# A change to a kernel

A Trainium2 kernel in Tile. Each change is traced through the code before it is run; then its result is given, and at the end why.

## The inputs

From the reference program:

~~~python
D_MODEL = 1024
BATCH = 1
SEQ = 128
DEPTH = 1
DEC_BATCH = 1
DEC_SEQ = 1024
PAST_LEN = 128
GRID_W = 64
HEAD_DIM = 64
WIDTH_A = D_MODEL // 2
N_HEADS_A = WIDTH_A // HEAD_DIM
WIN_R = 8
WIN_C = 16
WIDTH_B = D_MODEL // 4
N_GROUPS_B = 4
GROUP_B = WIDTH_B // N_GROUPS_B
WIDTH_C = D_MODEL // 4
POOL_WINDOWS = (2, 4, 8, 16)
GROUP_C = WIDTH_C // len(POOL_WINDOWS)
Q_BLOCK = 128
EPS = 1e-6
NEG_INF = -1e30
BASE_W = 4 * WIDTH_A + 2 * WIDTH_B + 2 * WIDTH_C
IN_WIDTH = BASE_W + 3 * D_MODEL
SPLIT_POINTS = (WIDTH_A, 2 * WIDTH_A, 3 * WIDTH_A, 4 * WIDTH_A,
                4 * WIDTH_A + WIDTH_B, 4 * WIDTH_A + 2 * WIDTH_B,
                4 * WIDTH_A + 2 * WIDTH_B + WIDTH_C, BASE_W,
                BASE_W + D_MODEL, BASE_W + 2 * D_MODEL)
kernel_name = 'hybrid_natten_fnet_pool_diffusion_step'
_drawn_inputs = setup_inputs
def setup_inputs(seed: int = 0) -> dict:
    key = jax.random.key(seed)
    ks = jax.random.split(key, 20)
    def nrm(k, shape, s):
        return jax.random.normal(k, shape, jnp.float32) * s
    return {
        'x_prompt': nrm(ks[0], (BATCH, SEQ, D_MODEL), 1.0),
        'x_sample': nrm(ks[1], (DEC_BATCH, DEC_SEQ, D_MODEL), 1.0),
        'cache_k': nrm(ks[2], (DEC_BATCH, DEPTH, N_HEADS_A, PAST_LEN, HEAD_DIM), 1.0),
        'cache_v': nrm(ks[3], (DEC_BATCH, DEPTH, N_HEADS_A, PAST_LEN, HEAD_DIM), 1.0),
        'c': nrm(ks[4], (DEC_BATCH, D_MODEL), 1.0),
        'c_ctx': nrm(ks[5], (D_MODEL,), 1.0),
        'norm_g': 1.0 + nrm(ks[6], (DEPTH, D_MODEL), 0.02),
        'w_ada': nrm(ks[7], (DEPTH, D_MODEL, 3 * D_MODEL), 0.5 * D_MODEL ** -0.5),
        'b_ada': nrm(ks[8], (DEPTH, 3 * D_MODEL), 0.01),
        'w_in': nrm(ks[9], (DEPTH, D_MODEL, IN_WIDTH), D_MODEL ** -0.5),
        'q_norm_g': 1.0 + nrm(ks[10], (DEPTH, HEAD_DIM), 0.02),
        'k_norm_g': 1.0 + nrm(ks[11], (DEPTH, HEAD_DIM), 0.02),
        'rpb': nrm(ks[12], (DEPTH, N_HEADS_A, 2 * WIN_R - 1, 2 * WIN_C - 1), 0.1),
        'w_fnet': nrm(ks[13], (DEPTH, WIDTH_B, WIDTH_B), WIDTH_B ** -0.5),
        'w_pool': nrm(ks[14], (DEPTH, len(POOL_WINDOWS), GROUP_C, GROUP_C), GROUP_C ** -0.5),
        'pool_scale': 1.0 + nrm(ks[15], (DEPTH, WIDTH_C), 0.02),
        'p_a': nrm(ks[16], (DEPTH, WIDTH_A, D_MODEL), WIDTH_A ** -0.5),
        'p_b': nrm(ks[17], (DEPTH, WIDTH_B, D_MODEL), WIDTH_B ** -0.5),
        'p_c': nrm(ks[18], (DEPTH, WIDTH_C, D_MODEL), WIDTH_C ** -0.5),
        'w_o': nrm(ks[19], (DEPTH, D_MODEL, D_MODEL), D_MODEL ** -0.5),
    }
def setup_inputs(seed=0):
    import zlib
    import numpy as np
    out = dict(_drawn_inputs(seed))
    spreads = {}
    factors = {'cache_k': 8.0,
     'cache_v': 7.521,
     'norm_g': 2.832,
     'b_ada': 4.419,
     'q_norm_g': 8.0,
     'k_norm_g': 2.739,
     'rpb': 8.0,
     'pool_scale': 8.0}
    for name, (base, spread) in spreads.items():
        noise = np.random.default_rng([zlib.crc32(name.encode()), seed]).standard_normal(out[name].shape)
        drawn = base * np.exp(spread * noise) if base else spread * noise
        out[name] = __import__('jax').numpy.asarray(drawn.astype(out[name].dtype))
    for name, factor in factors.items():
        out[name] = (out[name] * factor).astype(out[name].dtype)
    return out
~~~

## The kernel

This version passes the check below. Parts that the changes do not touch are left out, as marked.

~~~python
from contextlib import ExitStack
import ml_dtypes
import numpy as np
import concourse.bass as bass
import concourse.tile as tile
from concourse import mybir
from concourse.masks import make_identity
from concourse._compat import with_exitstack
F32 = mybir.dt.float32
F32R = mybir.dt.float32r
F16 = mybir.dt.float16
BF16 = mybir.dt.bfloat16
# ... lines 13 to 15 left out
AX = mybir.AxisListType
P = 128
D = 1024
KT = 8
NS = 1024
NT = 1152
CH = 384
EPS = 1e-6
KC0 = (0, 8, 24, 32)
CTYPE = (0, 1, 1, 2)
# ... lines 26 to 33 left out
def mixer_layer(ctx: ExitStack, tc: tile.TileContext, xs, xp, smalls, qgrow, kgrow, bgate, wss, wgate, w1, w3, pw, wo,
                kctx, vctx, rpbp, wfnet, wpool, masks, dftch, dce, dco, dso, dse, dpr, poolw, pooledge,
                y_prompt, y_sample, new_k, new_v):
    nc = tc.nc
    V, S, G, T = nc.vector, nc.scalar, nc.gpsimd, nc.tensor
    pers = ctx.enter_context(tc.tile_pool(name="pers", bufs=1))
# ... lines 40 to 50 stand in the diff
        hi = olp.tile([P, 512], F32R, tag="oh", name=f"oh_{name}", bufs=3)
        lo = olp.tile([P, 512], F32R, tag="ol", name=f"ol_{name}", bufs=3)
        V.tensor_copy(hi[:, :n], raw[:, :n])
        V.tensor_tensor(lo[:, :n], raw[:, :n], hi[:, :n].bitcast(F32), op=ALU.subtract)
        return hi, lo
# ... lines 56 to 74 stand in the diff
        V.tensor_tensor(sc_[:, 1:2], sc_[:, 0:1], shs, op=ALU.mult)
        V.reciprocal(sc_[:, 1:2], sc_[:, 1:2])
    def split16(hi, lo, raw, sc_):
        S.activation(hi, raw, AF.Copy, scale=sc_[:, 0:1])
        V.scalar_tensor_tensor(lo, raw, sc_[:, 0:1], hi, op0=ALU.mult, op1=ALU.subtract)
    def prep(pieces, name):
        unit = {"w": []}
        raws = []
        for i, src in enumerate(pieces):
            n = src.shape[-1]
            raw = wp.tile([P, WU], F32, tag="wr", name=f"wr_{name}{i}", bufs=NR)
# ... lines 86 to 96 stand in the diff
        for i, raw in enumerate(raws):
            n = raw.shape[-1]
            hi = wp.tile([P, WU], F16, tag="wh", name=f"wh_{name}{i}", bufs=8)
            lo = wp.tile([P, WU], F16, tag="wl", name=f"wl_{name}{i}", bufs=8)
# ... lines 101 to 107 left out
    def run(g, n=99):
        r = None
        for _ in range(n):
            x = next(g, None)
            if x is None:
                break
            r = x
        return r
    def mm3(out, lh, ll, rh, rl, first, last):
        T.matmul(out, lh, rh, start=first, stop=False)
        T.matmul(out, lh, rl, start=False, stop=False)
        T.matmul(out, ll, rh, start=False, stop=last)
    ident = pers.tile([P, P], F32, name="ident")
# ... lines 121 to 125 left out
    onesp = pers.tile([P, P], F32, name="onesp")
# ... lines 127 to 131 left out
    mhalf = pers.tile([P, 4], F32, name="mhalf")
    G.memset(mhalf, -0.5)
    col = pers.tile([P, 44], F32, name="col")
    sil = pers.tile([P, KT, 32], F32, name="sil")
# ... lines 136 to 141 left out
    ks_ = pers.tile([P, 8], F32, name="ks_")
    kb_ = pers.tile([P, 8], F32, name="kb_")
    with tc.tile_pool(name="hp", bufs=1, side="right") as hp:
        hh, hl = [], []
        for i in range(2):
            hh.append(hp.tile([P, 4, NT], F16, name=f"hh{i}"))
            hl.append(hp.tile([P, 4, NT], F16, name=f"hl{i}"))
# ... lines 149 to 156 left out
        munits = {}
        def m_load(i):
            if i < len(MORDER):
                munits[i] = prep_m(MORDER[i], f"m{i}")
                run(munits[i], 1)
        def m_ahead(i, c):
            if c == -1 and i + 2 < 9:
                m_load(i + 2)
            if c == -1 and i == 8:
                m_load(10)
            if c == -1 and i > 8:
# ... lines 168 to 174 stand in the diff
        def m_chunk(pt, wus, c):
            for k in range(KT):
                m_step(pt, wus, c, k)
        with tc.tile_pool(name="qkv", bufs=1) as qkv:
            def p1_mm(pt, t, wu, k, first, last):
                a = slice(t * P, (t + 1) * P)
                hi, lo = wu["w"][k // 2]
                b = slice((k % 2) * CH, (k % 2) * CH + CH)
# ... lines 183 to 189 stand in the diff
                    V.tensor_tensor(g[:, 2 * i:2 * i + 2], row.unsqueeze(1).to_broadcast([P, 2, 64]),
                                    gs4[:, 2 * i:2 * i + 2].unsqueeze(2).to_broadcast([P, 2, 64]), op=ALU.mult)
                f = qkv.tile([P, 4], F32, tag="vf", name=f"vf{p}", bufs=3)
                i8, sv, un, scv = (f[:, i:i + 1] for i in range(4))
# ... lines 194 to 197 left out
                V.reciprocal(un, sv)
                V.tensor_tensor(un, un, inv, op=ALU.mult)
                V.reciprocal(scv, un)
# ... lines 201 to 250 stand in the diff
                nc.sync.dma_start(qgb, qgrow.to_broadcast([P, 64]))
                nc.sync.dma_start(kgb, kgrow.to_broadcast([P, 64]))
                wa = {}
                xt = {}
                def load_wa(i):
                    w = st.tile([P, 2, 512], F32, tag="wa", name=f"wa{i}", bufs=NWA)
                    nc.sync.dma_start(w, wss[i // 4][:, 2 * (i % 4):2 * (i % 4) + 2])
                    wa[i] = w
# ... lines 259 to 264 stand in the diff
                ex = st.tile([P, 16], F32, name="ex")
# ... lines 266 to 300 stand in the diff
                    if j == 0:
                        pas[b] = bank("p1", f"pa{b}")
                    pa = pas[b]
                    for q in range(2):
# ... lines 305 to 313 stand in the diff
                    pbv = pb[:, :8].rearrange("p (j c) -> p j c", c=2)
                    kk = slice(2 * b, 2 * b + 2)
                    bsh = col[:, 24 + 2 * b:26 + 2 * b].unsqueeze(2).to_broadcast([P, 2, 2])
                    bsc = col[:, 32 + 2 * b:34 + 2 * b].unsqueeze(2).to_broadcast([P, 2, 2])
                    ng = col[:, 16 + 2 * b:18 + 2 * b].unsqueeze(2).to_broadcast([P, 2, 2])
                    V.tensor_tensor(sh[:, kk, :], pbv[:, 0:2], bsh, op=ALU.add)
                    V.tensor_tensor(gs[:, kk, :], pbv[:, 2:4], bsc, op=ALU.add)
                    V.tensor_scalar(gs[:, kk, :], gs[:, kk, :], 1.0, None, op0=ALU.add)
                    V.tensor_tensor(gs[:, kk, :], gs[:, kk, :], ng, op=ALU.mult)
# ... lines 323 to 345 left out
                def h_full(k, eng):
                    for a, c in ((slice(0, NS), 1), (slice(NS, NT), 0)):
                        if eng is S:
                            S.activation(xT[:, k, a], xT[:, k, a], AF.Identity, bias=sh[:, k, c:c + 1], scale=gs[:, k, c:c + 1])
                        else:
                            V.tensor_scalar(xT[:, k, a], xT[:, k, a], gs[:, k, c:c + 1], sh[:, k, c:c + 1], op0=ALU.mult, op1=ALU.add)
                def make_h(k):
                    a = slice(0, NT)
                    S.activation(hk(hh, k, a), xT[:, k], AF.Copy, scale=shs)
                    V.scalar_tensor_tensor(hk(hl, k, a), xT[:, k], shs, hk(hh, k, a), op0=ALU.mult, op1=ALU.subtract)
                def v_scales(vall):
                    vm = st.tile([P, 4], F32, name="vm")
                    V.tensor_reduce(vm, vall, axis=AX.X, op=ALU.max, apply_absolute_value=True)
                    pv = bank("po", "pvm")
# ... lines 360 to 369 left out
                def head_scales(kall):
# ... lines 371 to 381 left out
                    V.tensor_scalar(kd, ident[:8, :8], gm[:, 0:1], None, op0=ALU.mult)
                    pks = bank("po", "pks")
                    T.matmul(pks[:, :8], ones8, kd, start=True, stop=True)
# ... lines 385 to 451 stand in the diff
                    src = bass.AP(tensor=rpbp.tensor, offset=(2 * p + hd) * 23 * 63,
                                  ap=[[63, 8], [1, 16], [1, 993]])
                    nc.sync.dma_start(g[:, :993], src)
                    c["gt"][hd] = g
                def pair_loads(c):
                    p = c["p"]
                    kr = at.tile([P, 2, P], F32, tag="kr", name=f"kr{p}", bufs=1)
                    nc.sync.dma_start(kr, kctx[p])
                    vr = at.tile([P, 3, 2, 64], F32, tag="vr", name=f"vr{p}", bufs=1)
                    nc.sync.dma_start(vr, vctx[p].rearrange("p (r h d) -> p r h d", r=3, h=2))
                    ka = at.tile([P, 2, 1280], F16, tag="ka", name=f"ka{p}", bufs=2)
# ... lines 463 to 490 stand in the diff
                            T.transpose(ov, t_cols(toks[4 * g + j], hd), id16)
                    z = at.tile([P, 2, 512], F16, tag="q", name=f"q{p}_{g}", bufs=4)
                    S.copy(z.rearrange("p a b -> p (a b)"), pq.rearrange("p a b -> p (a b)"))
# ... lines 494 to 497 left out
                def group_k(c, g):
                    p, toks = c["p"], c["toks"]
                    pk = bank("po", f"pk{p}_{g}", (P, 2, 512), F16)
# ... lines 501 to 511 left out
                def setup_prompt(c):
                    p, toks = c["p"], c["toks"]
                    pq = bank("po", f"pqp{p}", (P, 4, P), F16)
                    for i in range(4):
                        T.transpose(pq[:, i], t_cols(toks[8], i), id16)
                    z = at.tile([P, 4, P], F16, tag="pq", name=f"pqz{p}", bufs=2)
# ... lines 518 to 528 left out
                def bias_tile(c, p, hd, rb, ct):
                    key = (hd, rb, ct)
                    if key not in c["bias"]:
                        b = at.tile([P, 16, 32], F32, tag="bias", name=f"bias{p}_{hd}_{rb}_{ct}", bufs=3)
# ... lines 533 to 536 left out
                        c0 = GC0[ct]
# ... lines 538 to 546 left out
                def stage_a(it):
                    p, hd, rb, cb = it["p"], it["hd"], it["rb"], it["cb"]
# ... lines 549 to 552 left out
                    if rb == 2:
                        z, zb = c["pq"]
                        T.matmul(pS[:, :P], z[:, hd], z[:, 2 + hd], start=True, stop=False)
                        T.matmul(pS[:, :P], z[:, hd], zb[:, hd], start=False, stop=True)
# ... lines 557 to 563 stand in the diff
                        T.matmul(pS, c["q"][rb][:, hd, bs],
                                 kx[:, hd].rearrange("p (r c) -> p r c", c=64)[:, r0:r0 + 16, KC0[cb]:KC0[cb] + 32],
                                 start=(i == 0), stop=(i == 1))
# ... lines 567 to 572 left out
                def stage_b(it):
                    tag, n = it["tag"], it["n"]
                    e = it["sn"] if n == 512 else at.tile([P, 512], F32, tag="sn", name=f"e{tag}", bufs=3)
                    sm_ = at.tile([P, 1], F32, tag="sm", name=f"sm{tag}", bufs=3)
                    S.activation(e[:, :n], it["sn"], AF.Exp, bias=it["mn"], scale=-1.0, accum_out=sm_)
                    ri = at.tile([P, 1], F32, tag="ri", name=f"ri{tag}", bufs=4)
                    V.reciprocal(ri, sm_)
# ... lines 580 to 592 stand in the diff
                    key = (rb, cb)
                    if key not in c["yt"]:
                        c["yt"][key] = at.tile([P, P], F32, tag="yt", name=f"yt{p}_{rb}_{cb}", bufs=6)
                    yt = c["yt"][key]
                    po = bank("po", f"po{tag}")
                    nk = n // P
                    pairs = ((0, 0), (0, 1), (1, 0))
# ... lines 600 to 605 left out
                def stage_e(it):
                    c = it["c"]
                    p, hd, rb, cb = it["p"], it["hd"], it["rb"], it["cb"]
# ... lines 609 to 618 left out
                def u_tiles():
                    for i in range(4):
                        for c in range(3):
# ... lines 622 to 633 stand in the diff
                ORDER = [(0, 2, 0), (1, 2, 0), (0, 0, 0), (0, 1, 0), (1, 0, 0), (1, 1, 0),
                         (0, 0, 1), (0, 0, 2), (0, 1, 1), (0, 1, 2), (1, 0, 1), (1, 0, 2), (1, 1, 1), (1, 1, 2),
                         (0, 0, 3), (0, 1, 3), (1, 0, 3), (1, 1, 3)]
                NI = len(ORDER)
# ... lines 638 to 643 stand in the diff
                    nextw["g"] = prep_pair(p) if p < 4 else prep_m(MORDER[0], "m0")
                    run(nextw["g"], 1)
                def next_step():
# ... lines 647 to 649 left out
                def chain():
                    for p in range(5):
                        ev = {}
                        def at_(n, f, *a):
                            ev.setdefault(n, []).append((f, a))
# ... lines 655 to 693 stand in the diff
                            yield
                ch = chain()
# ... lines 696 to 707 stand in the diff
                        it = items[it]
                        if (j + 2) % NI == NI - 1 and it["p"] < 3:
                            load_bias(pairs[it["p"] + 1], 1)
                        it["c"] = pairs[it["p"]]
# ... lines 712 to 729 stand in the diff
        with ExitStack() as bctx:
            th, tl = [None] * 4, [None] * 4
# ... lines 732 to 743 left out
            with ExitStack() as cctx:
# ... lines 745 to 861 left out
                HALVES = dict(oe=(2, 256, dse, 256), ee=(3, 0, dce, 258), oo=(2, 256, dso, 256), eo=(2, 0, dco, 256))
# ... lines 863 to 882 left out
                def over_channels(name, fh, fl):
                    nl, w0 = HALVES[name][:2]
# ... lines 885 to 985 left out
            with tc.tile_pool(name="gp", bufs=1, **TW) as gp:
# ... lines 987 to 1039 left out
        w2 = w2ctx.enter_context(tc.tile_pool(name="w2", bufs=1, side="right", **TW))
# ... lines 1041 to 1059 left out
        HN = NT // 2
# ... lines 1061 to 1066 left out
        with tc.tile_pool(name="ta", bufs=1, side="right", **TW) as tp:
# ... lines 1068 to 1091 left out
            with tc.tile_pool(name="tt", bufs=1, **TW) as tt:
                def combos(k, q):
                    def f(z):
                        return z
# ... lines 1096 to 1132 left out
        gx = ctx.enter_context(tc.tile_pool(name="gx", bufs=1, **TW))
# ... lines 1134 to 1252 left out
    with tc.tile_pool(name="fo", bufs=1, side="right", **TW) as fo:
# ... lines 1254 to 1256 left out
        def m_load(m):
            parts = []
            if m < 6:
                src = gx.tile([P, HN + 64], F32, tag="mr", name=f"mr{m}", bufs=2)
                nc.sync.dma_start(src, m_d[m][:, 512:NT])
                m_split(m, 1, src, slice(0, HN + 64), slice(0, HN + 64))
            else:
                m_split(m, 1, last_m[m - 6, 0], slice(512, HN), slice(0, HN - 512))
                m_split(m, 1, last_m[m - 6, 1], slice(0, HN), slice(HN - 512, NT - 512))
# ... lines 1266 to 1294 left out
    for rb in range(2):
        for ct, cb in ((0, 0), (1, 1), (2, 3)):
# ... lines 1297 to 1324 left out
    pw_ = np.zeros((P, 2), f8)
# ... lines 1326 to 1334 left out
    return dict(masks=mask.reshape(P, -1).astype(ml_dtypes.bfloat16), dftch=dch.reshape(P, -1).astype(f), dce=dce.astype(f),
                dco=dco.astype(f), dso=dso.astype(f), dse=dse.astype(f), dpr=dpr.astype(f), poolw=pw_.astype(f),
                pooledge=pe.reshape(P, -1).astype(f))
# ... lines 1338 to 1361 left out
    vc = a["cache_v"][0, 0].reshape(4, 2, 4, 32, 64)
# ... lines 1363 to 1374 left out
def kernel(**inputs):
# ... lines 1376 to 1383 left out
    for name in _INS:
        a = _np.ascontiguousarray(laid[name])
        arrays[f"in_{name}_dram"] = a
        args.append(nc.dram_tensor(f"in_{name}_dram", a.shape, _mybir.dt.from_np(a.dtype), kind="ExternalInput").ap())
    for i, (shape, dtype) in enumerate(_OUTS):
        dt = _mybir.dt.from_np(_np.dtype(dtype))
        args.append(nc.dram_tensor(f"out_{i}_dram", shape, dt, kind="ExternalOutput").ap())
# ... lines 1391 to 1393 left out
    yp, ys, nk, nv = (r.results[0][f"out_{i}_dram"] for i in range(4))
    return (yp.reshape(1, 128, 1024), ys.reshape(1, 1024, 1024), nk.reshape(1, 1, 8, 128, 64), nv.reshape(1, 1, 8, 128, 64))
~~~

## The check

Each version is built for the chip and then run in the instruction-level simulator with its race detector on. The run must end, and the outputs must be finite and agree with the reference within bounds. A version can fail by a data race, a semaphore race, a deadlock, NaN or inf, wrong values, a read of memory that it has not written, or a refusal by the build. The simulator fills memory that was never written with NaN and refuses most reads of bytes that still belong to an earlier tile. Tile gives a tile its slot at its first write; tiles of one tag take their slots in the order in which the code first writes them, while other ready work may be reordered; a deadlock over slots is found when the kernel is built.

## Change 1, to the kernel above

~~~diff
--- before.py
+++ after.py
@@ -40,11 +40,17 @@
     wctx = ctx.enter_context(ExitStack())
     wp = wctx.enter_context(tc.tile_pool(name="wp", bufs=1))
     pctx = ctx.enter_context(ExitStack())
-    ps = pctx.enter_context(tc.tile_pool(name="ps", bufs=1, space=bass.MemoryType.PSUM))
     dr = ctx.enter_context(tc.tile_pool(name="dr", bufs=1, space=bass.MemoryType.DRAM))
-    BANKS = {"p1": 2, "s": 2, "pt": 2, "po": 2}
+    BANKS = {}
+    psum = {}
+    def banks(name, **counts):
+        pctx.close()
+        psum["pool"] = pctx.enter_context(tc.tile_pool(name=name, bufs=1, space=bass.MemoryType.PSUM, reuse_waits="tile"))
+        BANKS.clear()
+        BANKS.update(counts)
+    banks("psa", p1=3, s=2, pt=1, po=2)
     def bank(tag, name, shape=(P, 512), dt=F32):
-        return ps.tile(list(shape), dt, tag=tag, name=name, bufs=BANKS[tag])
+        return psum["pool"].tile(list(shape), dt, tag=tag, name=name, bufs=BANKS[tag])
     def load_unit(src, n, name):
         raw = wp.tile([P, WU], F32, tag="wr", name=f"or_{name}", bufs=NR)
         nc.sync.dma_start(raw[:, :n], src)
@@ -56,19 +62,23 @@
     def squares(pool, raws, name):
         ss = pool.tile([P, len(raws)], F32, tag="wss", name=f"wss_{name}", bufs=3)
         for i, r in enumerate(raws):
-            n = r.shape[-1]
-            jk = pool.tile([P, 1024], BF16, tag="wjk", name=f"wjk_{name}{i}", bufs=1)
-            S.activation(jk[:, :n], r, AF.Square, scale=1.0 / 16384, accum_out=ss[:, i:i + 1])
+            square(pool, ss, r, i, name)
         return ss
+    def square(pool, ss, r, i, name):
+        n = r.shape[-1]
+        jk = pool.tile([P, 1024], BF16, tag="wjk", name=f"wjk_{name}{i}", bufs=1)
+        S.activation(jk[:, :n], r, AF.Square, scale=1.0 / 16384, accum_out=ss[:, i:i + 1])
     def pow2(x):
         V.tensor_scalar(x.bitcast(I32), x.bitcast(I32), 0x7F800000, None, op0=ALU.bitwise_and)
-    def scale_of(pool, ss, pk, name):
-        n = ss.shape[-1]
-        T.matmul(pk, onesp, ss, start=True, stop=True)
+    def scale_root(pool, pk, name):
         sc_ = pool.tile([P, 3], F32, tag="wsc", name=f"wsc_{name}", bufs=6)
         V.reduce_sum(sc_[:, 2:3], pk, axis=AX.X)
         G.tensor_scalar(sc_[:, 2:3], sc_[:, 2:3], 1e-36, None, op0=ALU.max)
         G.tensor_tensor(sc_[:, 0:1], sc_[:, 2:3], mhalf[:, 0:1], op=ALU.pow)
+        return sc_
+    def scale_of(pool, ss, pk, name):
+        T.matmul(pk, onesp, ss, start=True, stop=True)
+        sc_ = scale_root(pool, pk, name)
         pow2(sc_[:, 0:1])
         return sc_
     def inverse_of(sc_):
@@ -86,11 +96,17 @@
             nc.sync.dma_start(raw[:, :n], src)
             raws.append(raw[:, :n])
         yield unit
-        ss = squares(wp, raws, name)
+        ss = wp.tile([P, len(raws)], F32, tag="wss", name=f"wss_{name}", bufs=3)
+        for i, r in enumerate(raws):
+            square(wp, ss, r, i, name)
+            yield unit
+        pk = bank("po", f"pw_{name}")[:, :len(raws)]
+        T.matmul(pk, onesp, ss, start=True, stop=True)
         yield unit
-        pk = bank("po", f"pw_{name}")
-        sc_ = unit["sc"] = scale_of(wp, ss, pk[:, :len(raws)], name)
+        sc_ = unit["sc"] = scale_root(wp, pk, name)
         unit["inv"] = sc_[:, 1:2]
+        yield unit
+        pow2(sc_[:, 0:1])
         if "ready" in h_scale:
             inverse_of(sc_)
         yield unit
@@ -168,7 +184,7 @@
                 m_load(i + 2)
             if i + 1 < len(MORDER) and c < 2 and not (c == -1 and i == 8):
                 g = munits[i + 1]
-                n = {-1: 1, 0: 1, 1: 9}[c] + (i == 8 and c == 0)
+                n = {-1: 2, 0: 3 + 2 * (i == 8), 1: 9}[c]
                 r = run(g, n)
                 if c == 1:
                     munits[i + 1] = r
@@ -183,7 +199,7 @@
                 mm3(pt[:, :CH], hk(hh, k, a), hk(hl, k, a), hi[:, b], lo[:, b], first, last)
             def new_pair(p, wu):
                 inv = wu["inv"]
-                g = qkv.tile([P, 4, 64], F32, tag="grow", name=f"grow{p}", bufs=1)
+                g = qkv.tile([P, 4, 64], F32, tag="grow", name=f"grow{p}", bufs=2)
                 gs4 = qkv.tile([P, 4], F32, tag="gs4", name=f"gs4{p}", bufs=2)
                 for i, (row, sc_) in enumerate(((qgb, qs_), (kgb, ks_))):
                     V.tensor_scalar(gs4[:, 2 * i:2 * i + 2], sc_[:, 2 * p:2 * p + 2], inv, None, op0=ALU.mult)
@@ -201,50 +217,64 @@
                 v16 = qkv.tile([P, 9, 2, 2, 64], F16, tag="v16", name=f"v16{p}", bufs=2)
                 return {"p": p, "g": g, "inv": inv, "i8": i8, "sv": sv, "un": un, "scv": scv, "v": v16, "toks": {},
                         "v16": v16.rearrange("p t h c d -> p t (h c d)")}
-            def p1_evac(c, t, pt):
+            steps = {"n": 0, "todo": {}, "pool": 0}
+            def later(d, f, *a):
+                steps["todo"].setdefault(steps["n"] + max(1, d), []).append((f, a))
+            def tick():
+                steps["n"] += 1
+                for f, a in steps["todo"].pop(steps["n"], ()):
+                    f(*a)
+            def p1_done(c, t, pt, wait):
                 p = c["p"]
-                sq = qkv.tile([P, 256], F32, tag="sq", name=f"sq{p}_{t}", bufs=1)
+                sq = qkv.tile([P, 256], F32, tag="sq", name=f"sq{p}_{t}", bufs=2)
+                ss = qkv.tile([P, 4], F32, tag="ss", name=f"ss{p}_{t}", bufs=3)
+                rs = qkv.tile([P, 4], F32, tag="rs", name=f"rs{p}_{t}", bufs=3)
+                rg = qkv.tile([P, 4, 64], F32, tag="rg", name=f"rg{p}_{t}", bufs=3)
+                tk = qkv.tile([P, 256], F32, tag="tk", name=f"tk{p}_{t}", bufs=3)
+                t16 = qkv.tile([P, 4, 2, 64], F16, tag="tok", name=f"tok{p}_{t}", bufs=9)
+                pv = pt[:, 256:384].rearrange("p (h d) -> p h d", h=2)
+                tkv = tk.rearrange("p (g d) -> p g d", d=64)
                 S.activation(sq, pt[:, :256], AF.Square, scale=c["i8"])
-                ss = qkv.tile([P, 4], F32, tag="ss", name=f"ss{p}_{t}", bufs=3)
-                V.reduce_sum(ss, sq.rearrange("p (g d) -> p g d", d=64), axis=AX.X)
-                rs = qkv.tile([P, 4], F32, tag="rs", name=f"rs{p}_{t}", bufs=3)
-                G.tensor_scalar(rs, ss, EPS, None, op0=ALU.add)
-                G.tensor_tensor(rs, rs, mhalf, op=ALU.pow)
-                rg = qkv.tile([P, 4, 64], F32, tag="rg", name=f"rg{p}_{t}", bufs=2)
-                G.tensor_tensor(rg, c["g"], rs.unsqueeze(2).to_broadcast([P, 4, 64]), op=ALU.mult)
-                pv = pt[:, 256:384].rearrange("p (h d) -> p h d", h=2)
                 S.activation(c["v"][:, t, :, 0, :], pv, AF.Copy, scale=c["sv"])
-                V.scalar_tensor_tensor(c["v"][:, t, :, 1, :], pv, c["sv"], c["v"][:, t, :, 0, :], op0=ALU.mult, op1=ALU.subtract)
                 if t == 8:
                     vo = qkv.tile([P, P], F32, tag="vo", name=f"vo{p}", bufs=1)
                     S.activation(vo, pt[:, 256:384], AF.Copy, scale=c["inv"])
                     nc.sync.dma_start(new_v[2 * p:2 * p + 2].rearrange("h t d -> t h d"), vo.rearrange("p (h d) -> p h d", h=2))
-                return rg
-            def p1_norm(c, t, pt, rg):
-                p = c["p"]
-                tk = qkv.tile([P, 256], F32, tag="tk", name=f"tk{p}_{t}", bufs=2)
-                tkv = tk.rearrange("p (g d) -> p g d", d=64)
-                V.tensor_tensor(tk, pt[:, :256], rg.rearrange("p g d -> p (g d)"), op=ALU.mult)
-                if t == 8:
-                    nk = qkv.tile([P, 2, 64], F32, tag="nk", name=f"nk{p}", bufs=1)
-                    G.tensor_tensor(nk, tkv[:, 2:4], kb_[:, 2 * p:2 * p + 2].unsqueeze(2).to_broadcast([P, 2, 64]), op=ALU.mult)
-                    nc.sync.dma_start(new_k[2 * p:2 * p + 2].rearrange("h t d -> t h d"), nk)
-                t16 = qkv.tile([P, 4, 2, 64], F16, tag="tok", name=f"tok{p}_{t}", bufs=9)
-                S.copy(t16[:, :, 0], tkv)
-                V.tensor_tensor(t16[:, :, 1], tkv, t16[:, :, 0], op=ALU.subtract)
-                c["toks"][t] = t16
-            late = []
-            def p1_tiles(c, tiles, wu):
+                def roots():
+                    V.reduce_sum(ss, sq.rearrange("p (g d) -> p g d", d=64), axis=AX.X)
+                    G.tensor_scalar(rs, ss, EPS, None, op0=ALU.add)
+                    G.tensor_tensor(rs, rs, mhalf, op=ALU.pow)
+                    G.tensor_tensor(rg, c["g"], rs.unsqueeze(2).to_broadcast([P, 4, 64]), op=ALU.mult)
+                    V.scalar_tensor_tensor(c["v"][:, t, :, 1, :], pv, c["sv"], c["v"][:, t, :, 0, :], op0=ALU.mult, op1=ALU.subtract)
+                def normed():
+                    V.tensor_tensor(tk, pt[:, :256], rg.rearrange("p g d -> p (g d)"), op=ALU.mult)
+                    if t == 8:
+                        nk = qkv.tile([P, 2, 64], F32, tag="nk", name=f"nk{p}", bufs=1)
+                        G.tensor_tensor(nk, tkv[:, 2:4], kb_[:, 2 * p:2 * p + 2].unsqueeze(2).to_broadcast([P, 2, 64]), op=ALU.mult)
+                        nc.sync.dma_start(new_k[2 * p:2 * p + 2].rearrange("h t d -> t h d"), nk)
+                def first_part():
+                    S.copy(t16[:, :, 0], tkv)
+                def second_part():
+                    V.tensor_tensor(t16[:, :, 1], tkv, t16[:, :, 0], op=ALU.subtract)
+                    c["toks"][t] = t16
+                n = steps["n"]
+                steps["pool"] = at = max(n + wait, steps["pool"] + wait // 2 + 1)
+                later(1, roots)
+                later(at - n, normed)
+                later(at - n + 1, first_part)
+                later(at - n + 2, second_part)
+            def p1_tiles(c, tiles, wu, tags, wait):
                 p = c["p"]
                 for t in tiles:
-                    pt = bank({8: "po", 6: "s"}.get(t, "p1") if p == 0 else "p1", f"p1_{p}_{t}")
+                    pt = bank(tags.get(t, "p1"), f"p1_{p}_{t}")
                     for k in range(KT):
                         p1_mm(pt, t, wu, k, k == 0, k == KT - 1)
-                        if k == 6 and late:
-                            p1_norm(*late.pop())
+                        tick()
                         if k == KT - 1:
-                            late.append((c, t, pt, p1_evac(c, t, pt)))
+                            p1_done(c, t, pt, wait)
                         yield
+            man = ExitStack()
+            man.enter_context(tc.manual_schedule())
             with tc.tile_pool(name="st", bufs=1) as st:
                 sm = st.tile([44, P], F32, name="sm")
                 nc.sync.dma_start(sm, smalls)
@@ -259,6 +289,7 @@
                 def load_x(t):
                     xt[t] = st.tile([P, D], F32, tag="xt", name=f"xt{t}", bufs=6)
                     nc.sync.dma_start(xt[t], xs[t * P:(t + 1) * P, :] if t < 8 else xp)
+                V.memset(sil, 0.0)
                 pc = bank("po", "pc")
                 T.transpose(pc[:, :44], sm, ident[:44, :44])
                 V.tensor_copy(col, pc[:, :44])
@@ -266,35 +297,32 @@
                 S.activation(ex, col[:, 0:16], AF.Exp, scale=-1.0)
                 V.tensor_scalar(ex, ex, 1.0, None, op0=ALU.add)
                 V.reciprocal(ex, ex)
-                G.memset(sil, 0.0)
                 V.tensor_tensor(sil[:, :, 0:2].rearrange("p k c -> p c k"), ex.rearrange("p (c k) -> p c k", c=2),
                                 col[:, 0:16].rearrange("p (c k) -> p c k", c=2), op=ALU.mult)
                 V.reduce_sum(pick, ident.rearrange("p (g c) -> p c g", g=4)[:, 0:2], axis=AX.X)
+                xss = {}
                 def xnorms(ts):
-                    ss = st.tile([P, 4], F32, tag="xss", name=f"xss{ts[0]}", bufs=2)
+                    ss = xss[ts] = st.tile([P, 4], F32, tag="xss", name=f"xss{ts[0]}", bufs=2)
                     n = len(ts)
                     for i, t in enumerate(ts):
                         sq = st.tile([P, D], BF16, tag="xsq", name=f"xsq{t}", bufs=1)
                         S.activation(sq, xt[t], AF.Square, scale=1.0 / 32, accum_out=ss[:, i:i + 1])
                     G.tensor_scalar(ss[:, :n], ss[:, :n], EPS, None, op0=ALU.add)
                     G.tensor_tensor(ss[:, :n], ss[:, :n], mhalf[:, :n], op=ALU.pow)
+                def xscale(ts):
                     for i, t in enumerate(ts):
-                        V.tensor_scalar(xt[t], xt[t], ss[:, i:i + 1], None, op0=ALU.mult)
+                        V.tensor_scalar(xt[t], xt[t], xss[ts][:, i:i + 1], None, op0=ALU.mult)
                 early = 5
-                ebank = ["p1", "p1", "s", "s", "pt"]
+                ebank = ["p1", "p1", "p1", "s", "s"]
                 XG = ((0, 1, 2), (3, 4, 5), (6, 7, 8))
                 xT = st.tile([P, KT, NT], F32, name="xT")
-                hn = [0]
-                def x_groups():
-                    for ts in XG:
-                        for k in range(KT):
-                            pt = bank(("pt", "s")[hn[0] % 2], f"xt{k}_{ts[0]}")
-                            hn[0] += 1
-                            n = len(ts) * P
-                            for i, t in enumerate(ts):
-                                T.transpose(pt[:, i * P:(i + 1) * P], xt[t][:, k * P:(k + 1) * P], ident)
-                            S.copy(xT[:, k, ts[0] * P:ts[0] * P + n], pt[:, :n])
-                            yield ts[-1]
+                def x_group(ts):
+                    n = len(ts) * P
+                    for k in range(KT):
+                        pt = bank(("s", "pt", "s")[k % 3], f"xt{k}_{ts[0]}")
+                        for i, t in enumerate(ts):
+                            T.transpose(pt[:, i * P:(i + 1) * P], xt[t][:, k * P:(k + 1) * P], ident)
+                        (V.tensor_copy if k % 2 == 0 else S.copy)(xT[:, k, ts[0] * P:ts[0] * P + n], pt[:, :n])
                 pas = {}
                 def ada_piece(i):
                     b, j = divmod(i, 4)
@@ -305,9 +333,12 @@
                         k = 2 * j + q
                         g = 32 * (k % 4)
                         T.matmul(pa[g:g + 32], sil[:, k], wa[i][:, q], start=(k < 4), stop=(k >= 4), tile_position=(0, g))
+                ars = {}
+                def ada_row(b):
+                    ars[b] = st.tile([P, 512], F32, tag="ar", name=f"ar{b}", bufs=1)
+                    S.copy(ars[b], pas[b])
                 def ada_end(b):
-                    ar = st.tile([P, 512], F32, tag="ar", name=f"ar{b}", bufs=1)
-                    S.copy(ar, pas[b])
+                    ar = ars[b]
                     pb = bank("po", f"pb{b}")
                     for j in range(4):
                         T.matmul(pb[:, 2 * j:2 * j + 2], ar[:, j * P:(j + 1) * P], pick, start=True, stop=True)
@@ -385,67 +416,91 @@
                     V.tensor_scalar(qs_, pks[:, :8], -0.125, None, op0=ALU.mult)
                     V.reciprocal(ks_, pks[:, :8])
                     V.tensor_copy(kb_, pks[:, :8])
-                xg = x_groups()
                 prep0 = prep_pair(0)
-                for what in ("w0", "w1", 0, 1, 2, "w2", "w3", 3, 4, 5, "w4", "w5"):
+                wu0 = None
+                for what in ("w0", "w1", 0, 1, 2, "w2", "w3", 3, 4, 5, "w4", "w5", "w6", "w7", 6, 7, 8, "w8", "w9", "w10", "w11"):
                     load_x(what) if isinstance(what, int) else load_wa(int(what[1:]))
-                for i in range(16):
-                    ada_piece(i)
-                    if i + 6 < 16:
-                        if i == 6:
-                            run(prep0, 1)
-                        load_wa(i + 6)
-                    if i == 1:
-                        xnorms(XG[0])
-                        run(xg, 8)
-                        for t in XG[2]:
-                            load_x(t)
-                    if i == 3:
-                        xnorms(XG[1])
-                        run(xg, 8)
-                    if i == 7:
-                        xnorms(XG[2])
-                        run(xg, 8)
-                    if i % 4 == 3:
-                        ada_end(i // 4)
-                    if i == 11:
-                        for k in range(6):
-                            h_full(k, (S, V)[k % 2])
-                        wu0 = run(prep0, 6)
+                run(prep0, 1)
+                for i in range(12, 16):
+                    load_wa(i)
                 kall = st.tile([64, 4, 2, P], F32, tag="wa", name="kall", bufs=NWA)
                 nc.sync.dma_start(kall, kctx[:, 0:64].rearrange("a p h t -> p a h t"))
                 vall = st.tile([P, 4, P], F32, tag="wa", name="vall", bufs=NWA)
                 nc.sync.dma_start(vall, vctx[:, :, 0:P].rearrange("a p d -> p a d"))
+                ada_piece(0)
+                ada_piece(1)
+                xnorms(XG[0])
+                xscale(XG[0])
+                ada_piece(2)
+                ada_piece(3)
+                ada_row(0)
+                x_group(XG[0])
+                ada_end(0)
+                xnorms(XG[1])
+                xscale(XG[1])
+                ada_piece(4)
+                ada_piece(5)
+                x_group(XG[1])
+                ada_piece(6)
+                ada_piece(7)
+                ada_row(1)
+                xnorms(XG[2])
+                ada_end(1)
+                ada_piece(8)
+                xscale(XG[2])
+                x_group(XG[2])
+                for i in (9, 10, 11):
+                    ada_piece(i)
+                for k in range(4):
+                    h_full(k, (S, V)[k % 2])
+                ada_row(2)
+                ada_end(2)
+                run(prep0, 4)
+                h_full(4, V)
+                h_full(5, V)
+                ada_piece(12)
+                run(prep0, 1)
+                ada_piece(13)
+                run(prep0, 1)
+                ada_piece(14)
+                run(prep0, 3)
+                ada_piece(15)
+                ada_row(3)
+                ada_end(3)
                 hm = scale_h()
-                wu = wu0
+                wu0 = wu = run(prep0, 2)
+                make_h(0)
                 inverse_of(wu["sc"])
                 c0 = None
                 pts = [bank(ebank[t], f"p1_0_{t}") for t in range(early)]
-                for k in range(KT):
+                for k in range(6):
+                    for t in range(early):
+                        p1_mm(pts[t], t, wu, k, k == 0, False)
+                    if k == 0:
+                        make_h(1)
+                        h_full(6, V)
                     if k == 1:
-                        h_full(6, V)
+                        make_h(2)
+                        h_full(7, S)
+                    if k + 2 < KT and k > 1:
+                        make_h(k + 1)
                     if k == 2:
-                        h_full(7, S)
-                    make_h(k)
-                    if k < 6:
-                        for t in range(early):
-                            p1_mm(pts[t], t, wu, k, k == 0, False)
-                    if k == 3:
                         v_bound(hm)
                         head_scales(kall)
+                    if k == 3:
                         v_scales(vall)
+                    if k == 5:
+                        make_h(7)
                         c0 = new_pair(0, wu)
                 for t in range(early):
                     for k in (6, 7):
                         p1_mm(pts[t], t, wu, k, False, k == KT - 1)
-                    if late:
-                        p1_norm(*late.pop())
-                    late.append((c0, t, pts[t], p1_evac(c0, t, pts[t])))
+                        tick()
+                    p1_done(c0, t, pts[t], 8)
             yT_d = dr.tile([4, P, NT], F32, name="yT_d")
             u_d = dr.tile([4, P, NT], F32, name="u_d")
             with tc.tile_pool(name="at", bufs=1, reuse_waits="tile") as at:
                 mk = at.tile([P, 6, 12, 32], BF16, name="mk")
-                nc.sync.dma_start(mk, masks.rearrange("p (a b c) -> p a b c", a=6, b=12))
                 def load_bias(c, hd):
                     p = c["p"]
                     g = at.tile([P, 1008], F32, tag="gt", name=f"gt{p}_{hd}", bufs=3)
@@ -463,28 +518,32 @@
                     kb = at.tile([P, 2, 1280], F16, tag="kb", name=f"kb{p}", bufs=2)
                     c.update(kr=kr, vr=vr, ka=ka, kb=kb, q=[], bias={}, yt={}, vw=[], gt={})
                     load_bias(c, 0)
-                def pair_cached(c):
+                def cached_k(c, hd):
                     p = c["p"]
-                    kh = at.tile([P, 2, P], F16, tag="kh", name=f"kh{p}", bufs=1)
-                    kl = at.tile([P, 2, P], F16, tag="kl", name=f"kl{p}", bufs=1)
-                    for hd in range(2):
-                        f = ks_[:, 2 * p + hd:2 * p + hd + 1]
-                        S.activation(kh[:, hd], c["kr"][:, hd], AF.Copy, scale=f)
-                        V.scalar_tensor_tensor(kl[:, hd], c["kr"][:, hd], f, kh[:, hd], op0=ALU.mult, op1=ALU.subtract)
-                    for hd in range(2):
+                    kh = at.tile([P, P], F16, tag="kh", name=f"kh{p}{hd}", bufs=2)
+                    kl = at.tile([P, P], F16, tag="kl", name=f"kl{p}{hd}", bufs=2)
+                    f = ks_[:, 2 * p + hd:2 * p + hd + 1]
+                    S.activation(kh, c["kr"][:, hd], AF.Copy, scale=f)
+                    def rest():
+                        V.scalar_tensor_tensor(kl, c["kr"][:, hd], f, kh, op0=ALU.mult, op1=ALU.subtract)
                         for dst, up, dn in ((c["ka"], kh, kl), (c["kb"], kl, kh)):
                             d = dst[:, hd, 768:1024].rearrange("p (i a c) -> p i a c", i=4, a=2)
                             for src, r in ((up, slice(0, 64)), (dn, slice(64, P))):
-                                V.tensor_copy(d[r], src[r, hd].rearrange("p (i c) -> p i c", i=4).unsqueeze(2).to_broadcast([64, 4, 2, 32]))
+                                V.tensor_copy(d[r], src[r].rearrange("p (i c) -> p i c", i=4).unsqueeze(2).to_broadcast([64, 4, 2, 32]))
+                    later(1, rest)
+                def cached_v(c):
+                    p = c["p"]
                     vc = at.tile([P, 3, 2, 2, 64], F16, tag="vc", name=f"vc{p}", bufs=2)
                     S.activation(vc[:, :, :, 0, :], c["vr"], AF.Copy, scale=c["scv"])
-                    V.scalar_tensor_tensor(vc[:, :, :, 1, :], c["vr"], c["scv"], vc[:, :, :, 0, :], op0=ALU.mult, op1=ALU.subtract)
                     c["vc"] = vc.rearrange("p r h c d -> p r (h c d)")
+                    def rest():
+                        V.scalar_tensor_tensor(vc[:, :, :, 1, :], c["vr"], c["scv"], vc[:, :, :, 0, :], op0=ALU.mult, op1=ALU.subtract)
+                    later(1, rest)
                 def t_cols(t16, grp):
                     return t16[:, grp].rearrange("p c d -> p (c d)")
                 def group_q(c, g):
                     p, toks = c["p"], c["toks"]
-                    pq = bank("pt", f"pq{p}_{g}", (P, 2, 512), F16)
+                    pq = bank("po", f"pq{p}_{g}", (P, 2, 512), F16)
                     for hd in range(2):
                         for j in range(4):
                             ov = pq[:, hd].rearrange("p (b r c) -> p r b c", b=4, c=16)[:, 2 * j:2 * j + 2]
@@ -557,7 +616,7 @@
                         V.tensor_reduce(mn, pS[:, :P], axis=AX.X, op=ALU.min)
                         it.update(sn=pS[:, :P], mn=mn, n=P, vl=[c["v16"][:, 8, hs2]])
                         return
-                    bt = bias_tile(c, p, hd, rb, CTYPE[cb])
+                    bt = c["bias"][hd, rb, CTYPE[cb]]
                     bs = slice(cb * P, (cb + 1) * P)
                     r0 = 0 if rb == 0 else 4
                     for i, kx in enumerate((c["ka"], c["kb"])):
@@ -580,13 +639,14 @@
                     it.update(e=e, ri=ri)
                 def stage_c(it):
                     tag, n = it["tag"], it["n"]
-                    pt = bank("pt", f"pt{tag}")
+                    pt = it["pt"] = bank("pt", f"pt{tag}")
                     for j in range(n // P):
                         T.transpose(pt[:, j * P:(j + 1) * P], it["e"][:, j * P:(j + 1) * P], ident)
-                    pts = at.tile([P, 2, 512], F16, tag="pts", name=f"pts{tag}", bufs=2)
+                    pts = it["pts"] = at.tile([P, 2, 512], F16, tag="pts", name=f"pts{tag}", bufs=2)
                     S.copy(pts[:, 0, :n], pt[:, :n])
-                    V.tensor_tensor(pts[:, 1, :n], pt[:, :n], pts[:, 0, :n], op=ALU.subtract)
-                    it["pts"] = pts
+                def stage_c2(it):
+                    n, pts = it["n"], it["pts"]
+                    V.tensor_tensor(pts[:, 1, :n], it["pt"][:, :n], pts[:, 0, :n], op=ALU.subtract)
                 def stage_d(it):
                     tag, n, c = it["tag"], it["n"], it["c"]
                     p, hd, rb, cb = it["p"], it["hd"], it["rb"], it["cb"]
@@ -622,12 +682,16 @@
                             pt = bank("p1", f"u{i}_{c}")
                             for k in range(KT):
                                 m_step(pt, munits[i], c, k)
-                                if c == 0 and k == 0:
-                                    m_ahead(i, -1)
-                                if k == 4 and c < 2:
-                                    m_ahead(i, c)
+                                tick()
+                                n = c * KT + k
+                                if n == 0:
+                                    m_load(i + 2)
+                                if n in (2, 4, 8, 10, 13, 15, 18):
+                                    r = run(munits[i + 1], 1)
+                                    if n == 18:
+                                        munits[i + 1] = r
                                 if k == KT - 1:
-                                    ut = qkv.tile([P, CH], F32, tag="ut", name=f"ut{i}_{c}", bufs=1)
+                                    ut = qkv.tile([P, CH], F32, tag="ut", name=f"ut{i}_{c}", bufs=2)
                                     S.activation(ut, pt[:, :CH], AF.Copy, scale=munits[i]["inv"])
                                     nc.sync.dma_start(u_d[i][:, c * CH:(c + 1) * CH], ut)
                                 yield
@@ -638,6 +702,12 @@
                 items = [dict(p=p, hd=hd, rb=rb, cb=cb, tag=f"{p}_{hd}_{rb}_{cb}", last=(i == NI - 1))
                          for p in range(4) for i, (hd, rb, cb) in enumerate(ORDER)]
                 pairs = [c0, None, None, None]
+                BIASES = []
+                for hd, rb, cb in ORDER:
+                    if rb < 2 and (hd, rb, CTYPE[cb]) not in BIASES:
+                        BIASES.append((hd, rb, CTYPE[cb]))
+                first_use = [min(i for i, (hd, rb, cb) in enumerate(ORDER) if rb < 2 and (hd, rb, CTYPE[cb]) == b) for b in BIASES]
+                bias_at = {p * NI + f: (p, b) for p in range(4) for f, b in zip(first_use, BIASES)}
                 nextw = {}
                 def next_load():
                     p = nextw["p"]
@@ -655,39 +725,44 @@
                         nextw["p"] = p + 1
                         if p == 0:
                             c, wu = c0, wu0
+                            next_load()
+                            nc.sync.dma_start(mk, masks.rearrange("p (a b c) -> p a b c", a=6, b=12))
                             pair_loads(c)
-                            next_load()
-                            at_(1, pair_cached, c)
-                            at_(11, group_q, c, 0)
-                            at_(14, group_k, c, 0)
-                            at_(20, setup_prompt, c)
-                            at_(16, load_bias, c, 1)
-                            for n in (9, 13, 17, 20, 23, 26):
-                                at_(n, next_step)
-                            gen = p1_tiles(c, (8, 5, 6, 7), wu)
+                            load_bias(c, 1)
+                            for n in range(2, 13):
+                                at_(2 * n, next_step)
+                            at_(10, cached_k, c, 0)
+                            at_(12, cached_k, c, 1)
+                            at_(14, cached_v, c)
+                            at_(19, group_q, c, 0)
+                            at_(22, group_k, c, 0)
+                            at_(28, setup_prompt, c)
+                            gen = p1_tiles(c, (8, 5, 6, 7), wu, {8: "pt", 5: "po", 6: "p1", 7: "p1"}, 8)
                         elif p < 4:
                             wu = nextw["wu"]
                             c = pairs[p] = new_pair(p, wu)
                             at_(10, pair_loads, c)
+                            at_(18, next_load)
                             at_(20, setup_prompt, c)
-                            at_(18, next_load)
-                            at_(24, pair_cached, c)
-                            for n in (36, 42, 48, 53, 58, 63):
+                            at_(24, cached_k, c, 0)
+                            at_(27, cached_k, c, 1)
+                            at_(29, cached_v, c)
+                            for n in (32, 34, 36, 38) + (42, 44, 47) + (50, 54, 58, 62) if p < 3 else (34, 37, 42, 44, 47, 50, 54):
                                 at_(n, next_step)
                             at_(52, group_q, c, 0)
-                            at_(55, group_k, c, 0)
+                            at_(56, group_k, c, 0)
                             if p == 3:
-                                at_(66, m_load, 1)
-                            gen = p1_tiles(c, (8, 0, 1, 2, 3, 4, 5, 6, 7), wu)
+                                at_(60, m_load, 1)
+                            gen = p1_tiles(c, (8, 0, 1, 2, 3, 4, 5, 6, 7), wu, {}, 6)
                         else:
                             munits[0] = nextw["wu"]
-                            at_(6, lambda: p1_norm(*late.pop()))
                             gen = u_tiles()
                         if p > 0:
                             b = pairs[p - 1]
                             at_(4, windows, b)
-                            at_(12, group_q, b, 1)
-                            at_(15, group_k, b, 1)
+                            d = 6 if p == 1 else 0
+                            at_(11 + d, group_q, b, 1)
+                            at_(14 + d, group_k, b, 1)
                         for n, _ in enumerate(gen):
                             for f, a in ev.get(n, ()):
                                 f(*a)
@@ -696,12 +771,12 @@
                 def fill(n):
                     for _ in range(n):
                         next(ch, None)
-                fill(32 + 13)
-                LEAD = 16
-                done, want = 13.0, 13.0
+                fill(32 + 21)
+                LEAD = 17
+                done, want = 21.0, 21.0
                 for j in range(-2, len(items) + 2):
                     it = j + 2
-                    want += (72 - 13) / (LEAD - 1) if it < LEAD - 1 else (312 - 72) / (len(items) + 4 - LEAD + 1)
+                    want += (72 - 21) / (LEAD - 1) if it < LEAD - 1 else (312 - 72) / (len(items) + 4 - LEAD + 1)
                     q = int(want - done + 1e-6)
                     done += q
                     if it < len(items):
@@ -712,18 +787,25 @@
                         if "yT" not in it["c"]:
                             it["c"]["yT"] = at.tile([P, NT], F32, tag="yT", name=f"yT{it['p']}", bufs=1)
                         stage_a(it)
+                    if 0 <= j + 1 < len(items):
+                        stage_b(items[j + 1])
                     fill(min(1, q))
                     if 0 <= j - 2 < len(items):
                         stage_e(items[j - 2])
-                    if 0 <= j + 1 < len(items):
-                        stage_b(items[j + 1])
                     if 0 <= j < len(items):
                         stage_c(items[j])
                     if 0 <= j - 1 < len(items):
                         stage_d(items[j - 1])
+                    if 0 <= j < len(items):
+                        stage_c2(items[j])
+                    if j + 3 in bias_at:
+                        p, b = bias_at[j + 3]
+                        bias_tile(pairs[p], p, *b)
                     fill(q - 1)
                 for _ in ch:
                     pass
+            man.close()
+        banks("psb", p1=2, s=2, pt=2, po=2)
         olp = wctx.enter_context(tc.tile_pool(name="olp", bufs=1, reuse_waits="tile"))
         TW = dict(reuse_waits="tile")
         yctx = ctx.enter_context(ExitStack())
~~~

### Trace

1. The diff, in order.
- PSUM pools: `psa` has p1=3, s=2, pt=1, po=2, and `psb`, opened later, has 2 of each.
- `prep` yields after each square, after the `pk` matmul, after `scale_root` and after `pow2`.
- `m_ahead` gets new counts.
- `p1_evac`/`p1_norm` become `p1_done` with deferred `roots`, `normed`, `first_part`, `second_part`. Tags sq, rg, tk and grow gain a buffer each.
- `tc.manual_schedule()` covers the prologue and attention.
- The prologue is written out, and `sil` is now cleared by V.
- `pair_cached` splits into `cached_k` and `cached_v`. `group_q` moves to `po`.
- Bias tiles are built one iteration early, and `stage_c2` splits from `stage_c`.
- `LEAD`, `fill` and the event indices change.

2. PSUM: 3+2+1+2 = 8 and 2+2+2+2 = 8, against eight 2 KiB banks in the Trainium skill's PSUM page. `group_q`'s (P,2,512) F16 is 2048 bytes, one bank. `pctx.close()` on an empty ExitStack does nothing and the stack is reusable. `psb` opens after the chain is exhausted.

3. Prep counts. A pair has 4 pieces (`hi, lo = wu["w"][k // 2]`): load 1, squares 4, pk 1, root 1, pow2 1, which is 8, plus the splits. The prologue runs 1+4+1+1+3+2 = 12, and the chain 1+11 = 12, so 4 split yields fit. The yields of the split loop are in left-out lines. An m unit with 2 pieces would have 1+2+1+1+1+2 = 8. `u_tiles` has seven indices after the load, p==3 seven `next_step`s, and `m_ahead` 2+3+rest (5 at i==8), all consistent.

4. Do prologue reads precede writes? `h_full(0..3)` needs gs/sh from `ada_end(0)` and `(1)`, both earlier. h_full(4,5) follows `ada_end(2)`, and (6,7) follow `ada_end(3)`. make_h: 0 before the loop, 1 at k=0, 2 at k=1, 3 at k=2, 4 at k=3, 5 at k=4, then 6 and 7 at k=5. Each precedes its matmul; 6 and 7 precede the final loop. `new_pair` at k=5 follows `head_scales` (k=2) and `v_scales` (k=3). `inverse_of(wu["sc"])` precedes it too. Closed.

5. Can the sync queue block for ever? `load_x(6)` needs an `xt` slot (bufs=6), released by `x_group(XG[0])`. That needs x0..x2 and PE pieces 0..3, which need w0..w3; all are queued ahead of x6. If NWA were 6, w6 would wait for piece 0 and w12 for piece 6, whose w6 is ahead. No cycle shows; NWA is left out.

6. `p1_done` by hand. Early tiles finish at steps 2,4,6,8,10 with wait 8, so normed falls at 10,15,20,25,30. Tile 8 ends at 18 (normed 35), 5 at 26 (40), 6 at 34 (45), 7 at 42 (50). p1 slots: tile 6 starts after step 26 and takes tile 0's bank (free at 10), tile 7 takes tile 1's (15), and pair 1's tile 8 takes tile 2's (20). Pair 1's tile 0 starts at 50 with tile 6's bank free at 45. Closed.

7. Does `rg` (bufs=3) hang? Tile 3's rg is written at step 9, while tile 0's is read by `normed` at step 10. G waits there; V goes on through the `v16` subtraction, which needs no G result, to normed 0, whose rg is done. Tile 4 at step 11 waits for normed at 15, and tile 8 at 19 waits for normed at 20. Between those points V needs nothing queued on G behind the wait. Later ones are free in time (27 after 25, 35 after 30, 43 after 35). ss and rs rotate sooner. sq: tile 2's at step 6, tile 0's read at 3. The wait is finite.

8. `po` in pair 0: tile 5 holds a bank from index 8 to step 40. pw (12, read at 14), group_q (19), group_k (22) and setup_prompt (28) use the other. Slots come from whichever is free, so the second bank serves each in turn.

9. Are toks present? Index i of gen 0 is step 11+i. group_q at 19 is step 30; toks[3] is set at 27. setup_prompt at 28 is step 39; toks[8] is set at 37. Pair 1 index 17 is step 60; toks[7] is set at 52. For later pairs toks[7] comes 8 steps after the tile's end, while index 11 is 12 steps after. index 52 follows tile 3's end (39) by 13. `tok` has 9 slots: pair 1's first write at step 57 finds toks 0..3 freed at index 22.

10. Is `stage_a` ahead of its data? fill(53) runs pair 1 indices 0..20, including group_k at 20. Then 51/16 per item brings 72 after it=15, then 4 per iteration: 88 after it=19, so pair 2 indices 0..15 have run, including group_k(b,1) at 14. Item 20, the first rb=0 item of pair 1, comes next. Pairs 2 and 3: 160 after it=37 and 232 after it=55 give the same index 15. Closed, narrowly.

11. In-order S, PE and V with attention. sn (3): at stage_a(j+2), live items are j, j+1, j+2. s (2): a prompt item's pS stays until the next iteration's stage_b, leaving one bank. pt (1): stage_c(j), then stage_c2(j), before stage_c(j+1). pts (2): stage_d(j-1) and j. stage_d(j-1) reads both halves, and stage_c2(j-1) ran an iteration earlier.

12. `c["bias"][hd, rb, CTYPE[cb]]`: the tile for item i is made in iteration j=i-3, one before stage_a(i). The first needed is item 2, at j=-1. hd=1 of pair 1 is first used at item 22; its gt load is issued at it=17. Twelve biases rotate in 3 slots, each user emitted before the third successor.

13. Could an S write wait for a later PE read? Pair 2's `v16` is first written at index 7, it=17, while pair 0's last stage_d runs at it=20. Printed `vl` uses v16 only for rb=2, items 0 and 1; other windows pass through `windows`, whose body is left out, so this rests on `vw`. vc for pair 2 (index 29, it≈23) follows it=20; ka (index 25, it≈22) follows stage_a(17).

14. Space: grow, sq, rg and tk add 1 KiB each and ut 1.5 KiB; kh/kl keep their bytes. The total cannot be formed. GpSimd's new forms stay in SBUF.

15. Forecast: no fault follows from the printed lines. The riskiest access is item 20's `ka`/`kb` read in `stage_a`, closed by `at_(14 + d, group_k, b, 1)` reached at it=19. Residual risk lies in slot waits under fixed order through left-out `windows`. A pass is expected, with deadlock the main alternative.

Verdict before the run: it passes the check (chance of passing: 71 in 100).

### Result

The version passed the check. It also gave the right result on a Trainium2 chip.

## Why change 1 passed

A near version deadlocked:

~~~text
DeadlockException: Deadlock detected!
Tile grow1_1026 (needed by I-1029, InstTensorTensor from kernel.py::206) is waiting for a slot of tag 'grow' of pool 'qkv' (bufs=1); all of that tag's slots are held by grow0_630.
Tile p1_1_0_1106 (needed by I-1107, InstMatmult from kernel.py::133) is waiting for a slot of tag 'p1' of pool 'psa' (bufs=3); all of that tag's slots are held by p1_0_6_885, p1_0_7_965, p1_1_8_1041.
If the tiles on a line above must be live at the same time, raise bufs= for their tag or give some of them another tag.
  line 1473, in kernel: with _tile.TileContext(nc) as tc:
~~~

From that version to this one:

~~~diff
--- before.py
+++ after.py
@@ -200,5 +200,5 @@
             def new_pair(p, wu):
                 inv = wu["inv"]
-                g = qkv.tile([P, 4, 64], F32, tag="grow", name=f"grow{p}", bufs=1)
+                g = qkv.tile([P, 4, 64], F32, tag="grow", name=f"grow{p}", bufs=2)
                 gs4 = qkv.tile([P, 4], F32, tag="gs4", name=f"gs4{p}", bufs=2)
                 for i, (row, sc_) in enumerate(((qgb, qs_), (kgb, ks_))):
~~~

`p1_done` no longer reads `c["g"]` at once. Its `roots` does, one `tick` later. The early tiles use steps 1 to 10 and pair 0's generator steps 11 to 42. Tile 7 therefore ends at step 42 and its `roots` runs at step 43. Before that tick the chain enters p=1, where `new_pair(1, wu)` writes `grow1` on V.

With `bufs=1` that write needs the slot of `grow0`. Its last reader is `G.tensor_tensor(rg, c["g"], ...)` of tile 7, which needs `rs`, hence `ss`, hence `V.reduce_sum(ss, ...)`, queued on V behind the `grow1` write. V waits for G, and G for V.

The message names this: I-1029, an InstTensorTensor, waits for tag `grow` held by `grow0_630`. The second line follows, likely because tile 6's `normed` (step 45) sits on the stalled V, so `p1_0_6` keeps its bank and `p1_1_0` gets none.

`bufs=2` gives `grow1` its own slot. `grow2` returns to `grow0`'s, whose last read was at step 43, a whole pair earlier.

The rule, that a slot is free only after its tile's last reader, is not stated in the message, which names only the holder, but it fits the message. That V keeps the written order under `tc.manual_schedule()` is inferred from the code and fits the message. The old `p1_evac` read `c["g"]` immediately, so one slot sufficed there.

The trace in hindsight. The forecast was right, but the trace never tested `grow`: steps 1 and 14 only list its extra buffer. Step 7, which rotates `rg`, `ss`, `rs` and `sq`, is where it belonged.

False: step 15, "The riskiest access is item 20's `ka`/`kb` read"; the near version shows it is the `grow1` write before step 43, closed by `bufs=2`.

The other numbers recount: `normed` at 10, 15, 20, 25, 30, 35, 40, 45, 50; prep 12; the chain advances 51/16 per item up to it=15, then 4 per iteration.

Step 6's bank order agrees with the holders in the message. Steps 3, 5 and 13 leaned on left-out lines (split yields, NWA, `windows`), and step 8 on a guess about slot choice; the pass settles that none of these deadlocks here.

To carry over. When a reader of a per-pair tile is deferred under a fixed schedule, check whether the next pair's first write of that tag is now issued before the last deferred read. If it is, one slot can close a cycle through the writing engine.
